# A change to a kernel

A Trainium2 kernel in raw Bass. Each change is traced through the code before it is run; then its result is given, and at the end why.

## The inputs

From the reference program:

~~~python
D_MODEL = 1024
BATCH = 1
SEQ = 1024
DEPTH = 2
GRID_W = 64
CTX_LEN = 256
HEAD_DIM = 64
ROPE_THETA = 10000.0
EPS = 1e-6
Q_BLOCK = 128
NEG_INF = -1e30
ATTN_SCALE = HEAD_DIM ** -0.5
A_HEADS = 8
A_KV_HEADS = 2
B_HEADS = 8
B_KV_HEADS = 2
B_WINDOW = 128
C_WIDTH = 512
C_CONV = 31
D_HEADS = 8
NA_KH = 8
NA_KW = 16
A_Q = A_HEADS * HEAD_DIM
A_KV = A_KV_HEADS * HEAD_DIM
B_Q = B_HEADS * HEAD_DIM
B_KV = B_KV_HEADS * HEAD_DIM
D_W = D_HEADS * HEAD_DIM
EVEN_WIDTHS = (A_Q, A_KV, A_KV, A_Q, B_Q, B_KV, B_KV, B_Q)
ODD_WIDTHS = (C_WIDTH, C_WIDTH, C_WIDTH, D_W, D_W, D_W, D_W)
EVEN_IN = sum(EVEN_WIDTHS)
ODD_IN = sum(ODD_WIDTHS)
EVEN_MIX = A_Q + B_Q
ODD_MIX = C_WIDTH + D_W
DEPTH_2 = 1
CHUNK = 64
N_MIXERS = 4
GLA_HEADS = 4
GLA_DK = (D_MODEL // 2) // GLA_HEADS
GLA_DV = D_MODEL // GLA_HEADS
GLA_GATE_RANK = 16
GLA_TAU = 16.0
GLA_IN = 2 * GLA_HEADS * GLA_DK + 2 * GLA_HEADS * GLA_DV + GLA_GATE_RANK
POOL_WINDOWS = (2, 4, 8, 16)
POOL_GROUPS = len(POOL_WINDOWS)
def setup_inputs(seed=0):
    out = dict(first_inputs(seed))
    for name, value in second_inputs(seed + 1).items():
        if name != "x":
            out[name + "_2"] = value
    return out
def setup_inputs(seed=0):
    import zlib
    import numpy as np
    out = dict(_drawn_inputs(seed))
    spreads = {}
    factors = {'mod_b': 3.976,
     'norm_g': 5.072,
     'a_q_gain': 8.0,
     'a_k_gain': 8.0,
     'b_sink': 8.0,
     'c_dw_b': 8.0,
     'c_ln_g': 7.54,
     'c_ln_b': 8.0,
     'd_rpb': 8.0,
     'ffn_norm_w_2': 4.266,
     'final_norm_w_2': 2.838,
     'gla_norm_w_2': 4.95,
     'ffn_conv_b_2': 4.321}
    for name, (base, spread) in spreads.items():
        noise = np.random.default_rng([zlib.crc32(name.encode()), seed]).standard_normal(out[name].shape)
        drawn = base * np.exp(spread * noise) if base else spread * noise
        out[name] = __import__('jax').numpy.asarray(drawn.astype(out[name].dtype))
    for name, factor in factors.items():
        out[name] = (out[name] * factor).astype(out[name].dtype)
    return out
~~~

## The kernel

This version passes the check below. Parts that the changes do not touch are left out, as marked.

~~~python
from contextlib import ExitStack
import concourse.bass as bass
from concourse import mybir
from concourse.alu_op_type import AluOpType as ALU
ACT = mybir.ActivationFunctionType
F32 = mybir.dt.float32
AX_X = mybir.AxisListType.X
P = 128
LAT, CTX, D = 1024, 256, 1024
TOK = LAT + CTX
KT = D // P
BANK = 512
SLOT = 3 * BANK
HEADS, DH, QT = 8, 64, LAT // P
EPS = 1e-6
WSLOTS = 4
UP_T, DOWN_K = 44, 22
GH, GDV, CHUNK, NCH = 4, 256, 64, LAT // 64
# ... lines 19 to 24 left out
MOD0 = 16
# ... lines 26 to 28 left out
GBASE, NW = {}, 0
for _n, _c in STREAM:
    GBASE[_n] = NW
# ... lines 32 to 42 left out
OD_PAIRS, UP_PAIRS = 11, UP_T // 2 - 1
RES_PAIRS = 3
PAIR0 = {"od": 0, "odO": OD_PAIRS, "glaO": OD_PAIRS + RES_PAIRS, "up": OD_PAIRS + 2 * RES_PAIRS}
# ... lines 46 to 52 stand in the diff
    for ph in ("evA", "evB"):
        for m in range(5):
            out.append((ph, "qk", m))
            if ph == "evA" and m >= 1:
                out.append((ph, "ssq", m - 1))
        out += [(ph, "v", i) for i in range(TOK // P)]
        if ph == "evA":
# ... lines 60 to 72 left out
    out += [("glaO", "res", m) for m in range(2)]
    out += [("n4", "nrm", 0)]
    out += [("down", "res", m) for m in range(KT)]
    out += [("n5", "nrm", 0)]
# ... lines 77 to 82 stand in the diff
    steps = [dict() for _ in range(len(items) + 24)]
    at = -1
    for n, (g, j) in enumerate(items):
        steps[n]["F"] = n
        at = max(at + 1, first[g + 1] + 3)
        steps[at]["B"] = n
        steps[at + 2]["PV"] = n
# ... lines 90 to 104 left out
def program(nc, wall, wdown, wglr, wgate2, vec, xl_in, xc_in, consts, ropes, bmask, dmask, rpb, out):
    with ExitStack() as ctx:
# ... lines 107 to 117 left out
        MOD = sb("modulation", [P, 2, 24, 2])
# ... lines 119 to 124 left out
        ARENA = 41728
        A = sb("arena", [P, ARENA])
        expanded = nc.dram_tensor("expanded_bias", (HEADS, RPB_ROWS, GRID, GRID), F32, kind="Internal").ap()
        ps = ctx.enter_context(nc.psum_tensor("ps", [P, 8 * BANK], F32))
# ... lines 129 to 137 left out
        def vcol(name, i=0, n=1):
            return V[:, VOFF[name] + i:VOFF[name] + i + n]
        W = area(0, WSLOTS, KT * P).rearrange("p s (k m) -> p s k m", k=KT)
        H = area(4096, KT, TOK)
        QK = area(14336, 5, TOK)
        VE = area(20736, TOK // P, P)
        G = area(22016, KT, TOK)
# ... lines 145 to 200 left out
        def od_pair(q):
            if q < 3:
                return "conv", U[:, q + 1, PAD:PAD + LAT], SG
            kind = ("dk", "dq", "cg", "dg")[(q - 3) // 2]
# ... lines 205 to 210 left out
        w_mod = sem("mod_weights_used")
        late_in = [sem(f"late_mod_weights_in{i}") for i in range(3)]
        late_t = sem("late_mod_rows_summed")
        late_d = sem("late_mod_dve_step")
        ps_ready = sem("product_ready")
        ps_free = [sem(f"product_slot{i}_free") for i in range(2)]
# ... lines 217 to 231 left out
        late_mod_read = sem("late_modulation_sums_read")
# ... lines 233 to 244 left out
        h_ready = sem("h_ready")
        qk_done = sem("qk_ready")
        g_ready = sem("act_tiles_ready")
        v_ready = sem("v_ready")
# ... lines 249 to 299 left out
        def tile(ph, kind, i=0):
            t = TINDEX[(ph, kind, i)]
            return t, slot(t)
# ... lines 303 to 337 left out
        soft = {}
        for name, groups, ring, g_rows in (("A", [group_a(*x) for x in lat_ctx], LOW + HIGH, 0),
                                           ("B", [group_b(*x) for x in lat_ctx], LOW, 4)):
            items, first, plan = group_plan([len(gr["keys"]) for gr in groups])
            at = {"groups": groups, "items": items, "first": first, "plan": plan, "ring": ring[:-2], "sums": [XC_HIGH, ring[-1]],
                  "maxes": [XC_LOW, ring[-2]], "g_rows": g_rows,
                  "sink": name == "B"}
            for x in ("st", "filled", "masked", "maxed", "max_t", "reduced", "neg_max", "bcast", "shifted", "exped", "pooled",
                      "pv", "o_out", "den", "recip", "r_bcast", "mixed") + (("sink_in", "sink_out") if name == "B" else ()):
# ... lines 347 to 352 stand in the diff
                    at["misc"] += [("MT", st[f"M{half}"], half)] if f"M{half}" in st else []
                at["misc"] += [("MIX", st["MIX"], 0)] if "MIX" in st else []
                at["misc"] += [("DEN", st["DEN"], 0)] if "DEN" in st else []
            soft[name] = at
        def in_ring(at, n):
            return at["filled"], n + 1
        def scores_read(at, n):
            g, j = at["items"][n]
            return (at["maxed"], at["max_before"][g] + j) if j else in_ring(at, n)
# ... lines 362 to 364 left out
        def misc_free(at, use):
# ... lines 366 to 368 left out
            kind, g, h = at["misc"][i - 1]
# ... lines 370 to 399 left out
        TB, OB = 6 * BANK, 7 * BANK
        MROW = area(14336, MOD0 * P)[0:2, :]
        def mod_rows(m, n=1):
            q, r = divmod(m, 4)
            b = (TB if q == 3 else tile("mod0", "mod")[1] + q * BANK) + r * P
            return ps[0:2, b:b + n * P]
        def ring_of(g):
            i = g - GBASE["evO"]
            return g if i < 0 else g - 24 if i >= 32 else GBASE["evO"] + i // 4
# ... lines 409 to 419 stand in the diff
        def weights_done(g):
            ph = next(n for n, c in STREAM if GBASE[n] <= g < GBASE[n] + c)
            i = g - GBASE[ph]
            if ph == "mod0":
# ... lines 424 to 434 stand in the diff
                return u_u2, PAIR0["od"] + i // 2
            elif ph == "od":
                key = (ph, "cgl" if i == 0 else "cv", 0) if i < 2 else (ph, "v", TOK // P - 1)
# ... lines 438 to 441 left out
            elif ph == "gla":
                key = ((ph, "k", i) if i < 4 else (ph, "v", QT - 1) if i < 8 else (ph, "v", 2 * QT - 1) if i < 12 else
# ... lines 444 to 448 left out
            else:
                key = (ph, "res", i)
# ... lines 451 to 453 left out
        def _(sp):
            for dst, src in ((V[:, :], vec), (CST[:, :], consts)):
                sp.dma_start(dst, src).then_inc(first_loads, 16)
            def load_weight(g):
# ... lines 458 to 461 left out
                sp.dma_start(A[:, (r % WSLOTS) * 1024:(r % WSLOTS + 1) * 1024], wall[wall_tile(g)]).then_inc(w_in[r % WSLOTS], 16)
            for g in range(NW):
                if g == MOD0 + 2:
                    sp.dma_start(ROPE, ropes).then_inc(rope_in, 16)
                if g == GBASE["evO"]:
                    sp.wait_ge(qk_done, 10)
# ... lines 468 to 471 left out
                    sp.wait_ge(soft["B"]["mixed"], 10)
                    for m in range(KT):
# ... lines 474 to 476 left out
                        for i in range(3 * m, 3 * m + 3):
                            if m:
                                sp.wait_ge(late_t, 8 + 3 * m)
# ... lines 480 to 502 left out
            for m in range(KT):
# ... lines 504 to 513 left out
                if m >= 3:
                    sp.wait_ge(ps_ready, TINDEX[("down", "res", m - 2)] + 1)
                sp.dma_start(wd, wdown[m].rearrange("p (k m) -> p k m", k=DOWN_K)).then_inc(down_in[m % 2 if m else 2], 16)
                if m in (2, 3):
# ... lines 518 to 520 left out
                    if m == 3:
                        sp.wait_ge(ps_ready, TINDEX[("down", "res", 0)] + 1)
# ... lines 523 to 529 left out
        def _(pool):
# ... lines 531 to 582 left out
            for q in range(OD_PAIRS):
                g = GBASE["od"] + 2 * (q + 1)
                g1, g2 = (g + 1, g) if q < 3 else (g, g + 1)
# ... lines 586 to 651 left out
        def _(pe):
            def wait_slot(t):
                if t >= 2:
                    pe.wait_ge(ps_free[t % 2], t // 2)
            def wait_weight(g):
                pe.wait_ge(w_in[ring_of(g) % WSLOTS], 16 * (ring_of(g) // WSLOTS + 1))
            def product(key, g, rhs, chunks, k_ready=None):
                t, o = tile(*key)
                wait_weight(g)
                wait_slot(t)
                for k in range(KT):
                    if k_ready:
                        pe.wait_ge(*k_ready(k))
                    for c, n in chunks:
                        mm = pe.matmul(ps[:, o + c:o + c + n], W[:, ring_of(g) % WSLOTS, k, :], rhs(k, c, n),
                                       start=(k == 0), stop=(k == KT - 1))
                mm.then_inc(ps_ready, 1)
# ... lines 669 to 673 left out
            full = ((0, 512), (512, 512), (LAT, CTX))
            lat = ((0, 512), (512, 512))
            def hrow(k, c, n):
                return H[:, k, c:c + n]
            def first_norm_sums():
# ... lines 679 to 683 left out
                mm.then_inc(ps_ready, 1)
# ... lines 685 to 695 left out
            def norm_sums(ph):
# ... lines 697 to 703 left out
                mm.then_inc(ps_ready, 1)
                pe.wait_ge(rs_small, RS_STEP[ph])
                if ph == "n2":
                    t3, o3 = tile("n3", "nrm")
                    wait_slot(t3)
                    over_partitions(o3, 8, blocks).then_inc(ps_ready, 1)
# ... lines 710 to 718 left out
            for m in range(MOD0):
# ... lines 720 to 724 left out
                mm.then_inc(w_mod, 1)
# ... lines 726 to 729 left out
            mm.then_inc(ps_ready, 1)
            n_late = [0]
            def late_modulation(i0, n):
                if n_late[0]:
                    pe.wait_ge(late_mod_read, n_late[0])
                n_late[0] += 1
                for i in range(n):
                    pe.wait_ge(late_t, i0 + i + 1)
                    for a in range(2):
# ... lines 739 to 746 stand in the diff
                    pe.wait_ge(sq_ready, SQ_BASE["evA"] + m + 1)
# ... lines 748 to 772 stand in the diff
                s1, s2, s3, s4 = RES_S
                def last_product(q):
                    pe.wait_ge(c2_read, 2 * q + 1)
                    block_product(pair_banks(q)[2], s4, h22, False).then_inc(u_c12, 1)
                q0 = PAIR0[ph]
                for q in range(q0, q0 + RES_PAIRS):
                    g = GBASE[ph] + 2 * (q - q0 + 1)
# ... lines 780 to 783 left out
                    if q == q0 + 1:
                        for s in range(2):
                            pe.wait_ge(ps_free[s], (t_next + 1 - s) // 2)
# ... lines 787 to 806 left out
            def grid_attention(t_next):
                for s in range(2):
                    pe.wait_ge(ps_free[s], (t_next + 1 - s) // 2)
# ... lines 810 to 861 left out
                for s in range(PAIRS + 4):
# ... lines 863 to 870 left out
                        transposes(t, 3)
                    if 0 <= t - 1 < PAIRS:
# ... lines 873 to 879 stand in the diff
                def misc_wait(*use):
                    w = misc_free(at, use)
# ... lines 882 to 890 left out
                def fill(n):
                    g, j = items[n]
                    kt = groups[g]["keys"][j][0]
                    c0, c1 = groups[g]["q"]
                    if n >= 2:
                        pe.wait_ge(*scores_read(at, n - 2))
                    for half in range(2):
                        r = slice(64 * half, 64 * half + 64)
                        o = S_T + (2 * (n % 2) + half) * BANK
# ... lines 900 to 909 stand in the diff
                        for h in range(HEADS):
                            mm = pe.transpose(ps[:, NM_BC + h * P:NM_BC + (h + 1) * P],
                                              ST[:, g % 4, 1, h:h + 1].to_broadcast([P, P]), IDENT)
                        mm.then_inc(at["bcast"], 1)
                    if "F" in ahead:
                        fill(ahead["F"])
# ... lines 916 to 918 left out
                    if "PV" in st:
# ... lines 920 to 926 left out
                        for kv in range(2):
                            for half in range(2):
# ... lines 929 to 931 left out
                                mm = pe.matmul(ps[r, o:o + 256], VE[:, kt, 64 * kv:64 * kv + 64], heads,
                                               start=(j == 0 and kv == 0), stop=(j == len(groups[g]["keys"]) - 1),
                                               skip_group_check=True)
                        mm.then_inc(at["pv"], 1)
                    if "MIX" in st:
# ... lines 937 to 939 left out
                        for x in range(4):
                            for half in range(2):
                                h = 2 * x + half
                                mm = pe.matmul(ps[64 * half:64 * half + 64, MISC + x * P:MISC + (x + 1) * P],
                                               ST[:, g % 4, 2, h:h + 1].to_broadcast([P, 64]), IDENT, start=True, stop=True)
                        mm.then_inc(at["r_bcast"], 1)
                    if "DEN" in st:
                        g = st["DEN"]
                        pe.wait_ge(at["pooled"], at["max_before"][g + 1])
                        misc_wait("DEN", g, 0)
                        for h in range(HEADS):
# ... lines 951 to 968 stand in the diff
            for x, kind in enumerate(("cgl", "cv")):
                product(("od", kind, 0), g0 + x, hrow, lat, None if x else (lambda k: (h_ready, 8 + k + 1)))
            def od_last_part(q):
                pe.wait_ge(c2_read, 2 * q + 1)
                block_product(pair_banks(q)[2], OD_S[3], H[:, 4:8, 512:LAT], False).then_inc(u_c12, 1)
            for q in range(OD_PAIRS):
                g = g0 + 2 * (q + 1)
                wait_weight(g)
                wait_weight(g + 1)
                g1, g2 = (g + 1, g) if q < 3 else (g, g + 1)
                a1, a2 = [W[:, ring_of(x) % WSLOTS] for x in (g1, g2)]
                b = pair_banks(q)
                if q == 1:
                    for s in range(2):
                        pe.wait_ge(ps_free[s], (TINDEX[("od", "v", 0)] + 1 - s) // 2)
# ... lines 984 to 990 left out
                block_product(b[0], a1[:, 0:4, :], H[:, 0:4, 0:512], True).then_inc(u_c11, 1)
# ... lines 992 to 1011 left out
            def layer_norm_sums():
                t, o = tile("od", "lnm")
# ... lines 1014 to 1018 left out
                mm.then_inc(ps_ready, 1)
            def layer_norm_squares():
                t, o = tile("od", "lnv")
# ... lines 1022 to 1028 left out
                mm.then_inc(ps_ready, 1)
            for i in range(4):
                wait_weight(g0 + 24 + i)
            od_last_part(OD_PAIRS - 1)
            pe.wait_ge(c12_read, OD_PAIRS - 1)
            for i in range(TOK // P):
                t, o = tile("od", "v", i)
# ... lines 1036 to 1039 left out
                mm.then_inc(ps_ready, 1)
# ... lines 1041 to 1055 left out
            g0 = GBASE["gla"]
# ... lines 1057 to 1114 left out
            steps = GH * NCH
# ... lines 1116 to 1163 left out
            g1 = GBASE["glaO"]
# ... lines 1165 to 1186 left out
            g0 = GBASE["up"]
# ... lines 1188 to 1234 left out
            for m in range(KT):
# ... lines 1236 to 1248 left out
                mm.then_inc(ps_ready, 1)
            norm_sums("n5")
        @block.scalar
        def _(act):
# ... lines 1253 to 1257 left out
            def ready(ph, kind, i=0):
                t, o = tile(ph, kind, i)
                act.wait_ge(ps_ready, t + 1)
                return t, o
# ... lines 1262 to 1282 left out
            def modulate(layer, base):
                for k in range(KT):
# ... lines 1285 to 1287 left out
                    act.activation(H[:, k, 0:LAT], H[:, k, 0:LAT], ACT.Identity, bias=MOD[:, layer, k, 0:1],
                                   scale=MA[:, layer, k, 0:1]).then_inc(h_ready, 1)
            act.wait_ge(first_loads, 32)
            act.activation(SC[:, :, :], vcol("c", 0, 16).rearrange("p (k a) -> p k a", a=2), ACT.Silu).then_inc(silu_c, 1)
            squares("n0")
            for q in range(MOD0 // 4):
                if q == MOD0 // 4 - 1:
                    root("n0", 0, NRS("n0"))
                act.wait_ge(w_mod, 4 * q + 4)
                act.activation(MROW[:, 4 * q * P:4 * (q + 1) * P], mod_rows(4 * q, 4), ACT.Copy).then_inc(rows_in_sbuf, 1)
            act.wait_ge(mod_ready, 1)
            modulate(0, 0)
            def even_half(ph, first):
                for m in range(5):
                    t, o = ready(ph, "qk", m)
                    if first:
                        if m >= 2:
                            act.wait_ge(ps_ready, TINDEX[(ph, "ssq", m - 2)] + 1)
                        act.activation(QK[:, m, :], ps[:, o:o + TOK], ACT.Copy)
                        act.activation(SQ[:, m % 2, :], ps[:, o:o + TOK], ACT.Square).then_inc(sq_ready, 1)
                        act.wait_ge(sq_ready, SQ_BASE["evA"] + m + 1)
                        act.nop().then_inc(ps_free[t % 2], 1)
                        if m >= 1:
                            root("evA", m - 1, RS)
                    else:
                        act.activation(QK[:, m, :], ps[:, o:o + TOK], ACT.Copy,
# ... lines 1314 to 1327 stand in the diff
                act.wait_ge(x_saved, 16 * (KT // 2))
                def exp(u, a):
                    g, h = u // 4, 2 * (u % 4) + a
# ... lines 1331 to 1334 left out
                def copy(u, c):
# ... lines 1336 to 1340 left out
                    act.activation(DPT[:, u % 2, c * BANK:c * BANK + n], ps[:, D_TB[tg % 2]:D_TB[tg % 2] + n], ACT.Copy)\
                       .then_inc(d_t_free[tg % 2], 1)
                for s in range(PAIRS + 4):
                    if 0 <= s - 1 < PAIRS:
                        exp(s - 1, 0)
                    if 0 <= s - 2 < PAIRS:
                        copy(s - 2, 1)
                    if 0 <= s - 1 < PAIRS:
# ... lines 1349 to 1357 stand in the diff
                            act.wait_ge(at["masked"], sum(at["is_masked"][:n + 1]))
                        else:
                            act.wait_ge(at["st"], n + 1)
                        if n >= len(ring):
                            act.wait_ge(at["pv"], n - len(ring) + 1)
                            act.wait_ge(at["pooled"], pooled_upto(at, n - len(ring)))
                        o = S_T + 2 * (n % 2) * BANK
                        act.activation(ring[n % len(ring)], ps[:, o:o + 2 * BANK], ACT.Copy).then_inc(at["filled"], 1)
                    if at["sink"] and "NB" in st:
                        g = st["NB"]
                        act.wait_ge(at["sink_in"], g + 1)
                        act.activation(ST[:, g % 4, 3, :], ST[:, g % 4, 3, :], ACT.Exp).then_inc(at["sink_out"], 1)
                    if "B" in st:
                        n = st["B"]
                        act.wait_ge(at["shifted"], n + 1)
# ... lines 1373 to 1381 stand in the diff
            modulate(1, 8)
            t, o = ready("od", "cgl")
            act.activation(SG, ps[:, o:o + LAT], ACT.Sigmoid).then_inc(sig_ready, 1)
            act.wait_ge(sig_ready, 1)
            act.nop().then_inc(ps_free[t % 2], 1)
            def finish(kind, x):
                if kind == "conv":
                    act.activation(x, x, ACT.Sigmoid).then_inc(sig_ready, 1)
                elif kind == "dq":
                    act.activation(x, x, ACT.Copy, scale=scale_q).then_inc(g_ready, 1)
                else:
                    act.activation(x, x, ACT.Silu).then_inc(g_ready, 1)
            for q in range(OD_PAIRS):
                kind, first, second = od_pair(q)
# ... lines 1396 to 1399 left out
                act.activation(first[:, 0:512], ps[:, b[0]:b[0] + BANK], ACT.Copy).then_inc(u_copied, 1)
# ... lines 1401 to 1404 left out
                act.activation(first[:, 512:LAT], ps[:, b[0]:b[0] + BANK], ACT.Copy).then_inc(u_copied, 1)
# ... lines 1406 to 1408 left out
                act.activation(second[:, 0:512], ps[:, b[0]:b[0] + BANK], ACT.Copy).then_inc(u_copied, 1)
# ... lines 1410 to 1417 left out
            def evac(key, dst, n, func=ACT.Copy, scale=1.0):
                t, o = ready(*key)
                act.activation(dst, ps[:, o:o + n], func, scale=scale).then_inc(ps_free[t % 2], 1)
                act.wait_ge(ps_free[t % 2], t // 2 + 1)
                act.nop().then_inc(g_ready, 1)
            act.wait_ge(c12_read, OD_PAIRS)
            finish(*od_pair(OD_PAIRS - 1)[0:2])
            for i in range(TOK // P):
# ... lines 1426 to 1433 left out
                if i == 5:
                    for j in range(4):
                        act.wait_ge(ln_mul, j + 1)
                        act.activation(U[:, j, PAD:PAD + LAT], U[:, j, PAD:PAD + LAT], ACT.Silu, bias=vcol("ln_b", j),
                                       scale=vcol("ln_g", j)).then_inc(ln_act, 1)
# ... lines 1439 to 1444 left out
            act.activation(NRS("n2"), ps[:, o:o + LAT], ACT.Copy).then_inc(ps_free[t % 2], 1)
# ... lines 1446 to 1448 left out
            act.activation(GLR[0:16, :], ps[0:16, o:o + LAT], ACT.Copy).then_inc(ps_free[t % 2], 1)
            act.wait_ge(ps_free[t % 2], t // 2 + 1)
            act.nop().then_inc(glr_ready, 1)
# ... lines 1452 to 1531 left out
        def _(dve):
# ... lines 1533 to 1537 left out
            def ready(ph, kind, i=0):
                t, o = tile(ph, kind, i)
                dve.wait_ge(ps_ready, t + 1)
                return t, o
# ... lines 1542 to 1577 left out
            def token_reciprocals(ph):
# ... lines 1579 to 1593 left out
                dve.engine_nop().then_inc(ms_ready, 1)
                dve.wait_ge(sd_ready, MS_BASE[ph] + 1)
                dve.reciprocal(r, r).then_inc(rs_small, 1)
            def norm(ph, gain=None, dst=None):
# ... lines 1598 to 1601 left out
                for k in range(KT):
                    if ph in NORM_CTX:
                        dve.tensor_tensor(H[:, k, LAT:TOK], ps[:, o + LAT:o + TOK], XCv[:, k, :], ALU.mult)
                        dve.tensor_tensor(H[:, k, 0:LAT], rs, XL[:, k, :], ALU.mult).then_inc(hn, 1)
                    else:
                        dve.scalar_tensor_tensor(dst(k), XL[:, k, :], vcol(gain, k), rs, ALU.mult, ALU.mult).then_inc(h_ready, 1)
                if ph in NORM_CTX:
                    dve.wait_ge(hn, 2 * KT)
                else:
                    dve.wait_ge(h_ready, {"n4": 24, "n5": 32}[ph] + KT)
                dve.engine_nop().then_inc(ps_free[t % 2], 1)
            def two_norms():
# ... lines 1614 to 1616 left out
                for k in range(KT):
                    dve.scalar_tensor_tensor(HG[:, k, :], XL[:, k, :], GAIN23[:, k:k + 1], ps[:, o:o + LAT], ALU.mult, ALU.mult)\
                       .then_inc(h_ready, 1)
                dve.wait_ge(h_ready, 16 + KT)
                dve.engine_nop().then_inc(ps_free[t % 2], 1)
                t, o = tile("n2", "nrm")
                dve.wait_ge(ps_free[t % 2], t // 2 + 1)
# ... lines 1624 to 1627 left out
            def finish_mod(layer, n, src):
# ... lines 1629 to 1631 left out
                dve.scalar_tensor_tensor(MA[:, layer], MOD[:, layer, 8:16, :], 1.0, ng, ALU.add, ALU.mult).then_inc(mod_ready, 1)
            def first_modulation():
# ... lines 1634 to 1636 left out
                dve.engine_nop().then_inc(ps_free[t % 2], 1)
# ... lines 1638 to 1643 left out
            def late_rows(i0, n):
                w = late_weights(i0)[0]
                if n == 3:
                    w = area(18560, 3, KT * P).rearrange("p t (k m) -> p t k m", k=KT)
                for i in range(i0, i0 + n):
                    s, v = late_weights(i)[1]
                    dve.wait_ge(s, v)
                    if i >= 3:
                        dve.wait_ge(w_mod, MOD0 + i - 2)
                for k in range(KT):
                    for a in range(2):
                        t = LATE_T[:, i0 % 3, a * P:(a + 1) * P] if n == 1 else LATE_T[:, :, a * P:(a + 1) * P]
                        x = w[:, k, :] if n == 1 else w[:, :, k, :]
                        if k == 0:
                            ins = dve.tensor_scalar(t, x, SC[:, k, a:a + 1], None, ALU.mult)
                        else:
                            dve.wait_ge(late_d, n_late_d[0] - 1)
                            ins = dve.scalar_tensor_tensor(t, x, SC[:, k, a:a + 1], t, ALU.mult, ALU.add)
                        n_late_d[0] += 1
                        ins.then_inc(late_d, 1)
                dve.wait_ge(late_d, n_late_d[0])
                dve.engine_nop().then_inc(late_t, n)
            n_rope = [0]
            def rope(m):
                if n_rope[0]:
                    dve.wait_ge(qk_done, n_rope[0])
                n_rope[0] += 1
                x = QK[:, m, 0:LAT]
                link(dve.stream_shuffle(SW, x, [i ^ 1 for i in range(32)]))
# ... lines 1673 to 1678 stand in the diff
                def qknorm(m):
                    t, o = ready(ph, "ssq", m)
                    mean_square("evA", m, o, t, RS, TOK, DH)
                    dve.wait_ge(sq_ready, SQ_BASE["evA"] + m + 1)
                    gain = GQ[:, 0:1] if m < 4 else vcol("k_gain")
                    link(dve.scalar_tensor_tensor(QK[:, m, :], QK[:, m, :], gain, RS, ALU.mult, ALU.mult))
                    rope(m)
                for m in range(5):
                    if first:
                        if m >= 1:
                            qknorm(m - 1)
# ... lines 1690 to 1710 stand in the diff
                dve.wait_ge(x_saved, 16 * (KT // 2))
                def copy(u, c):
                    tg = 4 * u + c
# ... lines 1714 to 1761 left out
            def soft_attention(at):
                ring, groups, items, first = at["ring"], at["groups"], at["items"], at["first"]
# ... lines 1764 to 1786 left out
                        one = top
                    dve.tensor_tensor(top, ps[:, o:o + 2 * BANK], one, ALU.max).then_inc(at["maxed"], 1)
                for st in at["plan"]:
# ... lines 1790 to 1795 stand in the diff
                    if "RC" in st:
                        g = st["RC"]
                        r = ST[:, g % 4, 2, :]
# ... lines 1799 to 1806 left out
                    for half in range(2):
# ... lines 1808 to 1818 left out
                        if at["sink"]:
                            link(dve.tensor_tensor(nm, nm, NSINK[:, :], ALU.min))
                            dve.tensor_tensor(ST[:, g % 4, 3, :], nm, vcol("sink", 0, 8), ALU.add).then_inc(at["sink_in"], 1)
                        dve.engine_nop().then_inc(at["neg_max"], 1)
                    if "OM" in st:
                        g = st["OM"]
                        gv = mixed_in(g)
                        dve.wait_ge(at["r_bcast"], g + 1)
                        dve.wait_ge(at["o_out"], g + 1)
                        dve.tensor_tensor(gv, ps[:, MISC:MISC + BANK].rearrange("p (m q) -> p m q", m=4), gv, ALU.mult)\
                           .then_inc(at["mixed"], 1)
# ... lines 1830 to 1848 left out
            def residual_pairs(ph, gated, next_norm):
# ... lines 1850 to 1857 left out
                def finish_first(q):
# ... lines 1859 to 1862 left out
                    dve.engine_nop().then_inc(x_done, 1)
                    add_squares(next_norm, m)
                q0 = PAIR0[ph]
# ... lines 1866 to 1954 left out
            def od_first_block_12(q):
                kind, first, _ = od_pair(q)
# ... lines 1957 to 1964 left out
            for q in range(OD_PAIRS):
                kind, first, second = od_pair(q)
# ... lines 1967 to 2110 left out
def kernel(**inputs):
# ... lines 2112 to 2122 left out
    at = 0
# ... lines 2124 to 2126 left out
    order = np.concatenate([np.arange(h * DH, (h + 1) * DH) for t in range(4) for h in (t, t + 4)])
    ev = {s: np.concatenate([parts[s + "q"][:, order], parts[s + "k"], parts[s + "v"], parts[s + "g"]], axis=1) for s in "ab"}
    od = tiles(x["od_w_in"][0])
# ... lines 2130 to 2190 left out
~~~

## The check

Each version is built for the chip and then run in the instruction-level simulator with its race detector on. The run must end, and the outputs must be finite and agree with the reference within bounds. A version can fail by a data race, a semaphore race, a deadlock, NaN or inf, wrong values, a read of memory that it has not written, or a refusal by the build. The simulator fills memory that was never written with NaN and refuses most reads of bytes that still belong to an earlier tile.

## Change 1, to the kernel above

~~~diff
--- before.py
+++ after.py
@@ -46,7 +46,9 @@
 SUMS0 = {"od": 0, "odO": 4, "glaO": 8, "up": 12}
 OD_WALL = [*range(8), *range(20, 24), *range(16, 20), *range(12, 16), *range(24, 28), *range(8, 12)]
 def wall_tile(g):
-    i = g - GBASE["od"]
+    i, j = g - GBASE["od"], g - GBASE["evB"]
+    if 0 <= j < len(EVB_ORDER):
+        return GBASE["evB"] + EVB_WALL.index(EVB_ORDER[j])
     return GBASE["od"] + OD_WALL[i] if 0 <= i < len(OD_WALL) else g
 def product_tiles():
     out = [("n0", "nrm", 0), ("mod0", "mod", 0)]
@@ -77,6 +79,10 @@
     return out
 TILES = product_tiles()
 TINDEX = {key: t for t, key in enumerate(TILES)}
+EVB_ORDER = ["q0", "L0", "L1", "q1", "L2", "q2", "L3", "q3", "L4", "k", "L5", "v", "g0", "L6", "L7", "g1", "g2", "g3"]
+EVB_WALL = ["q0", "q1", "q2", "q3", "k", "v", "g0", "L0", "L1", "g1", "L2", "L3", "g2", "L4", "L5", "g3", "L6", "L7"]
+PARTS = [(k, c, n) for k in range(KT) for c, n in ((0, 512), (512, 512), (LAT, CTX))]
+EARLY_PARTS = [x for x in PARTS if x[0] < 4 or x[1] == 0]
 def group_plan(sizes):
     items = [(g, j) for g, n in enumerate(sizes) for j in range(n)]
     first = [sum(sizes[:g]) for g in range(len(sizes) + 1)]
@@ -347,6 +353,7 @@
                 at[x] = sem(f"att{name}_{x}")
             at["is_masked"] = [groups[g]["keys"][j][1] is not None for g, j in items]
             at["max_before"] = [first[g] - g for g in range(len(groups) + 1)]
+            at["starts"] = next(i for i, st in enumerate(plan) if "NB" in st)
             at["misc"] = []
             for st in plan:
                 for half in range(2):
@@ -409,11 +416,14 @@
         def in_ring_at(r):
             i = r - GBASE["evO"]
             return r if i < 0 else r + 24 if i >= 8 else GBASE["evO"] + 4 * i
+        def even_weight(ph, name):
+            order = EVB_ORDER if ph == "evB" else [x for x in EVB_WALL if x[0] != "L"]
+            return GBASE[ph] + order.index(name)
+        GATE_PS = 4 * BANK
         LATE_T = area(SCR + 4864, 3, 2 * P)
         def late_weights(i):
             if i < 8:
-                m, r = divmod(i, 2)
-                g = GBASE["evB"] + 7 + 3 * m + r
+                g = even_weight("evB", f"L{i}")
                 return W[:, ring_of(g) % WSLOTS], (w_in[ring_of(g) % WSLOTS], 16 * (ring_of(g) // WSLOTS + 1))
             i -= 8
             return area(18560 + 1024 * (i % 3), KT, P), (late_in[i % 3], 16 * (i // 3 + 1))
@@ -424,11 +434,12 @@
                 return w_mod, i + 1
             if ph == "evO":
                 return ps_ready, TINDEX[(ph, "res", i // 4)] + 1
-            if ph == "evB" and i >= 6:
-                m, r = divmod(i - 6, 3)
-                return (ps_ready, TINDEX[(ph, "gate", m)] + 1) if r == 0 else (late_t, 2 * m + r)
             if ph in ("evA", "evB"):
-                key = (ph, "qk", i) if i < 5 else (ph, "v", TOK // P - 1) if i == 5 else (ph, "gate", i - 6)
+                name = EVB_ORDER[i] if ph == "evB" else [x for x in EVB_WALL if x[0] != "L"][i]
+                kind, m = name[0], int(name[1:] or 4)
+                if kind == "L":
+                    return late_t, m + 1
+                key = (ph, "v", TOK // P - 1) if kind == "v" else (ph, "gate", m) if kind == "g" else (ph, "qk", m)
             elif ph == "od" and 8 <= i < 12:
                 return d_ctx, (i - 8) // 2 + 1
             elif ph == "od" and 2 <= i < 24:
@@ -739,8 +750,17 @@
                         mm = pe.matmul(ps[:, TB + 4 * i + 2 * a:TB + 4 * i + 2 * a + 2],
                                        LATE_T[:, (i0 + i if i0 < 8 else i) % 3, a * P:(a + 1) * P], ONES[:, 0:2], start=True, stop=True)
                     mm.then_inc(w_mod, 1)
+            def product_part(key, g, rhs, at, part):
+                t, o = tile(*key)
+                k, c, n = part
+                if key[1] == "gate":
+                    o = GATE_PS
+                if at == 0:
+                    wait_weight(g)
+                    wait_slot(t)
+                return pe.matmul(ps[:, o + c:o + c + n], W[:, ring_of(g) % WSLOTS, k, :], rhs(k, c, n),
+                                 start=(k == 0), stop=(k == KT - 1), skip_group_check=True)
             def even_half(ph, first):
-                g0 = GBASE[ph]
                 def ssq(m):
                     t, o = tile(ph, "ssq", m)
                     wait_slot(t)
@@ -748,25 +768,29 @@
                     for c, n in full:
                         mm = pe.matmul(ps[:, o + c:o + c + n], BONES, SQ[:, m % 2, c:c + n], start=True, stop=True)
                     mm.then_inc(ps_ready, 1)
-                for m in range(5):
-                    product((ph, "qk", m), g0 + m, hrow, full, (lambda k: (h_ready, k + 1)) if first and m == 0 else None)
+                for m, name in enumerate(("q0", "q1", "q2", "q3", "k")):
+                    if first or m:
+                        product((ph, "qk", m), even_weight(ph, name), hrow, full,
+                                (lambda k: (h_ready, k + 1)) if first and m == 0 else None)
                     if first and m >= 1:
                         ssq(m - 1)
-                wait_weight(g0 + 5)
+                    if not first and m in (2, 4):
+                        late_modulation(m - 2, 2)
+                gv = even_weight(ph, "v")
+                wait_weight(gv)
                 for i in range(TOK // P):
                     t, o = tile(ph, "v", i)
                     wait_slot(t)
                     for k in range(KT):
-                        mm = pe.matmul(ps[:, o:o + P], H[:, k, i * P:(i + 1) * P], W[:, (g0 + 5) % WSLOTS, k, :],
+                        mm = pe.matmul(ps[:, o:o + P], H[:, k, i * P:(i + 1) * P], W[:, gv % WSLOTS, k, :],
                                        start=(k == 0), stop=(k == KT - 1))
                     mm.then_inc(ps_ready, 1)
                 if first:
                     ssq(4)
-                for m in range(4):
-                    g = g0 + 6 + (m if first else 3 * m)
-                    product((ph, "gate", m), g, hrow, full)
-                    if not first:
-                        late_modulation(2 * m, 2)
+                for m in range(3):
+                    if not first and m:
+                        late_modulation(2 * m + 2, 2)
+                    product((ph, "gate", m), even_weight(ph, f"g{m}"), hrow, full)
             def output_pairs(ph, t_next):
                 h11, h12, h21, h22 = RES_IN[ph]
                 t1, t2, t3, t4 = RES_T
@@ -873,7 +897,9 @@
                         values(t - 1)
                     if s >= 6 and s % 4 == 2:
                         spread(s // 4 - 1)
-            def soft_attention(at, t_next):
+            def soft_attention(ph, at, tail_part, tail_parts):
+                t_next = TINDEX[(ph, "gate", 3)]
+                starts = at["starts"]
                 ring, groups, items, first = at["ring"], at["groups"], at["items"], at["first"]
                 for sl in range(2):
                     pe.wait_ge(ps_free[sl], (t_next + 1 - sl) // 2)
@@ -900,10 +926,24 @@
                         mm = pe.matmul(ps[:, o:o + BANK], QK[r, 4, kt * P:(kt + 1) * P], QK[r, 0:4, c0:c1],
                                        start=True, stop=True)
                     mm.then_inc(at["st"], 1)
+                def gate_parts(a, b):
+                    for i in range(a, b):
+                        mm = product_part((ph, "gate", 3), even_weight(ph, "g3"), hrow, i, PARTS[i])
+                        if i == len(PARTS) - 1:
+                            mm.then_inc(ps_ready, 1)
+                if ph == "evB":
+                    pe.wait_ge(late_mod_read, 4)
+                gate_parts(0, 6)
+                pe.wait_ge(qk_done, 5 if ph == "evA" else 10)
+                pe.wait_ge(v_ready, 10 if ph == "evA" else 20)
                 fill(0)
-                for st, ahead in zip(at["plan"], at["plan"][1:] + [{}]):
+                for i, (st, ahead) in enumerate(zip(at["plan"], at["plan"][1:] + [{}])):
+                    if i < starts - 1:
+                        gate_parts(6 + 18 * i // (starts - 1), 6 + 18 * (i + 1) // (starts - 1))
                     if "NB" in st:
                         g = st["NB"]
+                        if g == 0:
+                            pe.wait_ge(ps_free[t_next % 2], t_next // 2 + 1)
                         pe.wait_ge(at["neg_max"], g + 1)
                         if g:
                             pe.wait_ge(at["shifted"], first[g])
@@ -951,18 +991,39 @@
                             mm = pe.matmul(ps[:, MISC + 2 * h:MISC + 2 * h + 2], at["sums"][g % 2][:, h * P:(h + 1) * P], ONES[:, 0:2],
                                            start=True, stop=True)
                         mm.then_inc(at["den"], 1)
+                    i -= len(items)
+                    if i >= 0:
+                        if i == 0:
+                            for n in (len(items) - 2, len(items) - 1):
+                                pe.wait_ge(*scores_read(at, n))
+                        steps = len(at["plan"]) - len(items)
+                        for x in range(tail_parts * i // steps, tail_parts * (i + 1) // steps):
+                            tail_part(x)
+            def q_part(x):
+                mm = product_part(("evB", "qk", 0), even_weight("evB", "q0"), hrow, x, PARTS[x])
+                if x == len(PARTS) - 1:
+                    mm.then_inc(ps_ready, 1)
+            def grow(k, c, n):
+                return G[:, k, c:c + n]
+            def output_part(x):
+                if x == 0:
+                    pe.wait_ge(soft["A"]["mixed"], 10)
+                    pe.wait_ge(soft["B"]["mixed"], 4)
+                product_part(("evO", "res", 1), GBASE["evO"] + 4, grow, x, EARLY_PARTS[x])
             even_half("evA", True)
-            pe.wait_ge(qk_done, 5)
-            pe.wait_ge(v_ready, 10)
-            soft_attention(soft["A"], TINDEX[("evB", "qk", 0)])
+            soft_attention("evA", soft["A"], q_part, len(PARTS))
             pe.wait_ge(soft["A"]["mixed"], 10)
             even_half("evB", False)
-            pe.wait_ge(qk_done, 10)
-            pe.wait_ge(v_ready, 20)
-            soft_attention(soft["B"], TINDEX[("evO", "res", 0)])
+            soft_attention("evB", soft["B"], output_part, len(EARLY_PARTS))
             pe.wait_ge(soft["B"]["mixed"], 10)
             for m in range(KT):
-                product(("evO", "res", m), GBASE["evO"] + 4 * m, lambda k, c, n: G[:, k, c:c + n], full)
+                if m == 1:
+                    late = [x for x in PARTS if x not in EARLY_PARTS]
+                    for x in late:
+                        mm = product_part(("evO", "res", 1), GBASE["evO"] + 4, grow, len(EARLY_PARTS), x)
+                    mm.then_inc(ps_ready, 1)
+                else:
+                    product(("evO", "res", m), GBASE["evO"] + 4 * m, grow, full)
                 late_modulation(8 + 3 * m, 3)
             norm_sums("n1")
             g0 = GBASE["od"]
@@ -1314,14 +1375,16 @@
                                        scale=scale_q if m < 4 else 1.0).then_inc(ps_free[t % 2], 1)
                         act.wait_ge(ps_free[t % 2], t // 2 + 1)
                         act.nop().then_inc(raw_ready, 1)
+                for i in range(TOK // P):
+                    t, o = ready(ph, "v", i)
+                    if i == 0 and not first:
+                        act.wait_ge(soft["A"]["pv"], len(soft["A"]["items"]))
+                    act.activation(VE[:, i, :], ps[:, o:o + P], ACT.Copy).then_inc(ps_free[t % 2], 1)
+                    act.wait_ge(ps_free[t % 2], t // 2 + 1)
+                    act.nop().then_inc(v_ready, 1)
                 if first:
-                    for i in range(TOK // P):
-                        t, o = ready(ph, "v", i)
-                        act.activation(VE[:, i, :], ps[:, o:o + P], ACT.Copy).then_inc(ps_free[t % 2], 1)
-                        act.wait_ge(ps_free[t % 2], t // 2 + 1)
-                        act.nop().then_inc(v_ready, 1)
                     root("evA", 4, RS)
-                for m in range(4):
+                for m in range(3):
                     t, o = ready(ph, "gate", m)
                     act.activation(G[:, (0 if first else 4) + m, :], ps[:, o:o + TOK], ACT.Silu).then_inc(ps_free[t % 2], 1)
             def grid_attention():
@@ -1349,9 +1412,12 @@
                         exp(s - 1, 1)
                     if 0 <= s - 2 < PAIRS:
                         copy(s - 2, 2)
-            def soft_attention(at):
+            def soft_attention(ph, at):
                 ring, items = at["ring"], at["items"]
-                for st in at["plan"]:
+                for i, st in enumerate(at["plan"]):
+                    if i == at["starts"] - 1:
+                        t, _ = ready(ph, "gate", 3)
+                        act.activation(G[:, at["g_rows"] + 3, :], ps[:, GATE_PS:GATE_PS + TOK], ACT.Silu).then_inc(ps_free[t % 2], 1)
                     if "F" in st:
                         n = st["F"]
                         if at["is_masked"][n]:
@@ -1373,9 +1439,9 @@
                         p = ring[n % len(ring)]
                         act.activation(p, p, ACT.Exp).then_inc(at["exped"], 1)
             even_half("evA", True)
-            soft_attention(soft["A"])
+            soft_attention("evA", soft["A"])
             even_half("evB", False)
-            soft_attention(soft["B"])
+            soft_attention("evB", soft["B"])
             squares("n1")
             root("n1", 0, RT[:, 0:TOK // P])
             act.wait_ge(mod_ready, 2)
@@ -1673,6 +1739,12 @@
                 link(dve.tensor_tensor(x, x, ROPE[:, 0, :], ALU.mult))
                 link(dve.tensor_tensor(SW, SW, ROPE[:, 1, :], ALU.mult))
                 dve.tensor_tensor(x, x, SW, ALU.add).then_inc(qk_done, 1)
+            def late_gate_rows(i):
+                dve.wait_ge(w_mod, MOD0 + i + 2)
+                dve.tensor_tensor(MOD[:, 0, MOD0 + i:MOD0 + i + 2, :],
+                                  ps[:, TB:TB + 8].rearrange("p (m a d) -> p m a d", a=2, d=2)[:, :, :, 0],
+                                  vcol("mod_b", MOD0 + i, 2).unsqueeze(2).to_broadcast([P, 2, 2]), ALU.add)\
+                   .then_inc(late_mod_read, 1)
             def even_half(ph, first):
                 if first:
                     dve.wait_ge(rope_in, 16)
@@ -1690,21 +1762,15 @@
                     else:
                         dve.wait_ge(raw_ready, m + 1)
                         rope(m)
-                for i in range(0 if first else TOK // P):
-                    t, o = ready(ph, "v", i)
-                    if i == 0:
-                        dve.wait_ge(soft["A"]["pv"], len(soft["A"]["items"]))
-                    dve.tensor_copy(VE[:, i, :], ps[:, o:o + P]).then_inc(ps_free[t % 2], 1)
-                    dve.wait_ge(ps_free[t % 2], t // 2 + 1)
-                    dve.engine_nop().then_inc(v_ready, 1)
-                for m in range(0 if first else 4):
-                    late_rows(2 * m, 1)
-                    late_rows(2 * m + 1, 1)
-                    dve.wait_ge(w_mod, MOD0 + 2 * m + 2)
-                    dve.tensor_tensor(MOD[:, 0, MOD0 + 2 * m:MOD0 + 2 * m + 2, :],
-                                      ps[:, TB:TB + 8].rearrange("p (m a d) -> p m a d", a=2, d=2)[:, :, :, 0],
-                                      vcol("mod_b", MOD0 + 2 * m, 2).unsqueeze(2).to_broadcast([P, 2, 2]), ALU.add)\
-                       .then_inc(late_mod_read, 1)
+                        if m in (2, 4):
+                            late_gate_rows(m - 2)
+                        for i in ((0, 1), (2,), (3,), (4,), (5,))[m]:
+                            late_rows(i, 1)
+                if not first:
+                    late_gate_rows(4)
+                    late_rows(6, 1)
+                    late_rows(7, 1)
+                    late_gate_rows(6)
                 if first:
                     qknorm(4)
             def grid_attention():
@@ -1790,6 +1856,9 @@
                     if "OE" in st:
                         g = st["OE"]
                         gv = mixed_in(g)
+                        if g == 0:
+                            t = TINDEX[("evA" if at is soft["A"] else "evB", "gate", 3)]
+                            dve.wait_ge(ps_free[t % 2], t // 2 + 1)
                         dve.wait_ge(at["pv"], first[g + 1])
                         dve.tensor_tensor(gv, ps[:, PV_O:PV_O + BANK].rearrange("p (m q) -> p m q", m=4), gv, ALU.mult)\
                            .then_inc(at["o_out"], 1)
~~~

### Trace

1. Hunks in order.
- `wall_tile`: maps evB stream places to wall tiles.
- `EVB_ORDER`, `EVB_WALL`, `PARTS`, `EARLY_PARTS`: new tables.
- `at["starts"]`: plan index of the first NB.
- `even_weight`, `GATE_PS = 4 * BANK`, `late_weights`, `weights_done`: new weight order.
- PE `product_part`; `even_half` drops evB qk 0 and gate 3 and moves `late_modulation`.
- PE `soft_attention`: gate 3 in pieces at the head, and `q_part` or `output_part` in the tail.
- PE evO loop: res 1 is finished late.
- ACT: v copies for both halves, three gates, gate 3 inside attention.
- DVE: `late_gate_rows`, late rows among the ropes, VE copies removed, a wait at OE.

2. Are the weight tables consistent? Both lists hold 18 names. The wall has g0 at 6, L0 and L1 at 7 and 8, g1 at 9, which is the old `7 + 3 * m + r`. Without L, evA gives q0..q3, k, v, g0..g3, the old indices 0 to 9. `int(name[1:] or 4)` gives 4 for k. With `MOD0 = 16`, evA is taken to start at 16, evB at 26 and evO at 44; v of evB is 37, and `ring_of` is the identity there, so `gv % WSLOTS` is right.

3. Can the four-slot ring deadlock in evB? Place j needs place j-4 done.
- DVE at m=0 does rope 0 and rows 0 and 1 (L0, L1). PE runs q1 (place 3), then q2 (place 5, needs L0), then `late_modulation(0, 2)`.
- DVE at m=1 does row 2. At m=2 it waits for raw_ready 3, ropes, then waits for w_mod 18, which that modulation supplies; row 3 (place 6) needs L1.
- PE runs q3, k (place 9, needs q2), then `late_modulation(2, 2)`, which needs late_t 4, given by row 3 at m=2.
- DVE row 4 needs L2 done. `late_gate_rows(2)` gets w_mod 20. Row 5 needs L3.
- v (place 11) needs q3; g0 needs L4; `late_modulation(4, 2)` needs rows 4 and 5. Rows 6 and 7 need k and L5. g1 needs v, g2 needs g0, g3 needs L6.
No cycle appears.

4. Is `LATE_T[i % 3]` overwritten early? Row 3 waits for w_mod 17, row 6 for 20, row 7 for 21; each is already met by the preceding `late_gate_rows`. TB is rewritten only after `late_mod_read` reaches `n_late`. The area `SCR + 4864` is now written while SW is live; the address of SW is left out, so an overlap cannot be checked.

5. Which PSUM slots do the early products use? Counting the list: n0 0, mod0 1, evA qk and ssq 2 to 10, v 11 to 20. With ssq 4 at 21 and gates at 22 to 25, evB qk 0 is 26, v 31 to 40, gates 41 to 44, evO res 0 45 and res 1 46. Lines 60 to 72 are left out, so this assumes four gates and eight res in the obvious order. Tiles 26 and 46 are even, so with `SLOT = 3 * BANK` they sit in banks 0 to 2. NB of the last group still runs in the tail, so an odd tile would be suspect; the even number avoids that if NM_BC is above bank 3.

6. Does gate 3 collide with attention? It covers banks 4, 5 and half of 6. Scores need four banks, NM_BC two, PV_O one, MISC one: all eight. The values are left out, but the added waits fit scores at 0 to 3, NM_BC at 4 and 5, and PV_O at 6. PE waits for `ps_free[t_next % 2]` before the first transposes into NM_BC, and PV follows on the same PE queue, where the Trainium skill's TensorE page says matmuls start and complete in program order. TB in bank 6 is covered in evB by `pe.wait_ge(late_mod_read, 4)`: the calls at 0, 2, 4 and 6 give exactly four.

7. Is gate 3 complete when ACT wants it? Pieces run 0 to 6, then to 24 at plan index `starts - 2`, where part 23 increments ps_ready. ACT waits at `starts - 1`, ahead of its own F there. PE up to `starts - 2` fills item `starts - 1`, needing scores of item `starts - 3` only. PE at `starts - 1` fills item `starts`, needing DVE's maximum of item `starts - 2`, which is already copied. NB at `starts` waits for the ACT increment: tile 25 gives ps_free[1] >= 13, tile 44 gives ps_free[0] >= 23, matching the counts. No cycle.

8. Are G rows ready for DVE? Gates 0 to 2 are covered by PE waiting both `ps_free` up to `t_next` before the first fill. Row 3 is covered by the OE wait at g == 0 on the same tile number.

9. Tail of A: q0 overwrites score banks. At i == 0 PE waits `scores_read` for the last two items, whose banks are 0-1 and 2-3, the contract `fill` uses for a reuse. Then `wait_slot(26)` asks ps_free[0] >= 13, satisfied by tile 24. ps_ready rises to 27 after gate 3's 26. ACT's write of QK[:, 0] waits for that count, and every fill precedes it in PE order. qk 1 (tile 27) asks ps_free[1] >= 13, given by gate 3.

10. VE on ACT: the first copy waits for all `soft["A"]["pv"]`, so old readers are done; v_ready still reaches 20, and PE waits for it before `fill(0)`.

11. Tail of B: `EARLY_PARTS` is 12 parts for k < 4 plus 4 with c = 0. Columns 0 to 511 of rows 4 to 7 need the first four 128-query groups; `mixed >= 4` covers them if latents come first, as `lat_ctx` suggests. Rows 0 to 3 have A's mixed 10. Group 3's MIX lies many steps before `len(items)`, so the wait can be met. The late 8 parts finish banks 1 and 2; the three column chunks are in separate banks, each started once at k = 0, and nothing else starts there. This respects the PSUM page's warning that a starting matmul clears the whole bank's bits. Res 0 uses banks 3 to 5, late modulation bank 6. ps_ready rises 46 then 47, in tile order.

12. Is the weight of res 1 loaded before B's mixed reaches 10? `ring_of(48)` is 45, and its slot is freed by g1. SP waits for qk_done 10, then lines 468 to 471 are left out, then it waits for `mixed` 10. If the res 1 load came only after that wait, PE would stall in the tail and hang. The gap between the two waits has room for preloading the ring, but it is not printed.

13. Operands: ACT and DVE reading PSUM and writing SBUF is legal, and no output exceeds its tensor. The DVE late rows use the same instructions as before.

14. Weighing: no printed line shows a fault. The riskiest new access is the q0 product over score banks in the tail of A, closed by the two `scores_read` waits. The main remaining doubt is the unseen load of res 1, then the unseen scratch addresses. The forecast is a pass, with a hang as the likeliest alternative.

Verdict before the run: it passes the check (chance of passing: 73 in 100).

### Result

The version passed the check. It also gave the right result on a Trainium2 chip.

## Why change 1 passed

A near version failed with a data race:

~~~text
PsumBankConflict: PSUM bank conflict (core 0): PE WRITE(ps) and the earlier DVE READ(ps) both use PSUM bank 6, partitions 0-31, and nothing orders them: the earlier instruction is DVE instruction #449 and engine PE is only synchronized with DVE instructions through #448.
Prior Instruction I-12202 : DVE TensorTensor wait:S[mod_weights_used]>=24 out=[dt.float32@modulation_set+44:[[96, 128], [1, 4]]] in=[dt.float32@ps_set+3072:[[4096, 128], [2, 4]], dt.float32@vectors_set+38:[[446, 128], [1, 2], [0, 2]]] op=AluOpType.add  update:S[late_modulation_sums_read]++1
[cut]
~~~

From that version to this one:

~~~diff
--- before.py
+++ after.py
@@ -354,4 +354,5 @@
             at["is_masked"] = [groups[g]["keys"][j][1] is not None for g, j in items]
             at["max_before"] = [first[g] - g for g in range(len(groups) + 1)]
+            at["starts"] = next(i for i, st in enumerate(plan) if "NB" in st)
             at["misc"] = []
             for st in plan:
@@ -899,5 +900,5 @@
             def soft_attention(ph, at, tail_part, tail_parts):
                 t_next = TINDEX[(ph, "gate", 3)]
-                starts = next(i for i, st in enumerate(at["plan"]) if "NB" in st)
+                starts = at["starts"]
                 ring, groups, items, first = at["ring"], at["groups"], at["items"], at["first"]
                 for sl in range(2):
@@ -931,4 +932,6 @@
                         if i == len(PARTS) - 1:
                             mm.then_inc(ps_ready, 1)
+                if ph == "evB":
+                    pe.wait_ge(late_mod_read, 4)
                 gate_parts(0, 6)
                 pe.wait_ge(qk_done, 5 if ph == "evA" else 10)
@@ -1413,9 +1416,7 @@
                 ring, items = at["ring"], at["items"]
                 for i, st in enumerate(at["plan"]):
-                    if "NB" in at["plan"][i + 1] if i + 1 < len(at["plan"]) else False:
-                        if at["plan"][i + 1]["NB"] == 0:
-                            t, _ = ready(ph, "gate", 3)
-                            act.activation(G[:, at["g_rows"] + 3, :], ps[:, GATE_PS:GATE_PS + TOK], ACT.Silu)\
-                               .then_inc(ps_free[t % 2], 1)
+                    if i == at["starts"] - 1:
+                        t, _ = ready(ph, "gate", 3)
+                        act.activation(G[:, at["g_rows"] + 3, :], ps[:, GATE_PS:GATE_PS + TOK], ACT.Silu).then_inc(ps_free[t % 2], 1)
                     if "F" in st:
                         n = st["F"]
~~~

The weakest place is bank 6 at the head of B's attention. Gate 3 starts at `GATE_PS = 4 * BANK`, column 2048, and is `TOK` = 1280 columns wide, so its third chunk covers columns 3072 to 3327. That is the start of bank 6, and `TB = 6 * BANK` holds the late modulation sums there. `gate_parts(0, 6)` already contains that chunk for k = 0 and 1.

DVE reads those sums in `late_gate_rows`. PE waits for earlier reads only inside `late_modulation`: the four evB calls wait for nothing, 1, 2 and 3. No call waits for the fourth read until evO. The added `pe.wait_ge(late_mod_read, 4)` orders it.

The near version lacks that line. Its message names DVE #449 with `mod_weights_used` >= 24, output at `modulation` + 44 = 2 * (16 + 6), input at column 3072: this is `late_gate_rows(6)`. PE is ordered only through #448, likely the `engine_nop` that raises `late_t`, the last DVE count PE had waited for.

The deciding rule is in the message and the PSUM page: two engines may not touch one bank and quadrant unordered. The page says the chip raises an error when two such accesses coincide; no chip run of the near version is shown. The other differing hunks only restate `starts` and the ACT test.

The trace in hindsight. The forecast was right. Step 6 decided it: gate 3 reaches "half of 6", and the wait for 4 matches the calls at 0, 2, 4 and 6. Step 14 ranks the q0 product as riskiest, yet the near run broke at bank 6. 

Steps 2, 5, 6, 7, 11 and 12 lean on left-out lines: the stream's start numbers, `slot`, the bank values, the group plan, and SP's preload; step 4 leaves the address of `SCR + 4864` open. The pass settles for the simulator that the run ends, so the load of res 1 in step 12 does not hang, and that the scratch area of step 4 raises no fault.

To carry over. When a product is moved to a new PSUM offset, work out every bank its full width reaches, and for each earlier reader of those banks find the wait PE makes on its last read, since a wait made at each reuse leaves the final read unordered.
